# A change to a kernel

A Trainium2 kernel in raw Bass. Each change is traced through the code before it is run; then its result is given, and at the end why.

## The inputs

From the reference program:

~~~python
D_MODEL = 1024
BATCH = 1
SEQ = 512
DEPTH = 2
GRID_W = 64
N_MEM = 256
EPS = 1e-6
POOL_WIDTH = D_MODEL // 2
POOL_GROUPS = 4
POOL_GROUP_W = POOL_WIDTH // POOL_GROUPS
POOL_WINDOWS = (2, 4, 8, 16)
MLA_HEADS = 8
MLA_NOPE = 64
MLA_ROPE = 32
MLA_V = 64
MLA_QK = MLA_NOPE + MLA_ROPE
Q_LORA = D_MODEL // 4
KV_LORA = D_MODEL // 8
ROPE_THETA = 10000.0
Q_BLOCK = 128
W_IN_EVEN = POOL_WIDTH + Q_LORA + KV_LORA + MLA_ROPE
MIX_EVEN = POOL_WIDTH + MLA_HEADS * MLA_V
NA_HEADS = 16
NA_HEAD_DIM = 64
NA_KH = 8
NA_KW = 16
NA_WIDTH = NA_HEADS * NA_HEAD_DIM
MEM_HEADS = 4
MEM_HEAD_DIM = D_MODEL // MEM_HEADS
D_FF = 4 * D_MODEL
CTX_LEN = 256
N_RET_HEADS = 4
RET_HEAD_DIM = 128
N_GLA_HEADS = 4
GLA_KEY_DIM = 64
GLA_VAL_DIM = 128
GLA_GATE_RANK = 16
GLA_GATE_NORM = 16.0
D_FF_2 = 4 * D_MODEL
CHUNK = 64
ROPE_BASE = 10000.0
LN2 = 0.6931471805599453
RET_W = N_RET_HEADS * RET_HEAD_DIM
GLA_K = N_GLA_HEADS * GLA_KEY_DIM
GLA_V = N_GLA_HEADS * GLA_VAL_DIM
MIX_W = RET_W + GLA_V
def setup_inputs(seed=0):
    out = dict(first_inputs(seed))
    for name, value in second_inputs(seed + 1).items():
        if name != "x":
            out[name + "_2"] = value
    return out
def setup_inputs(seed=0):
    import zlib
    import numpy as np
    out = dict(_drawn_inputs(seed))
    spreads = {}
    factors = {'mix_norm_g': 4.163,
     'xattn_norm_g': 8.0,
     'mem_q_g': 8.0,
     'mem_tok_norm_g': 8.0,
     'mem_k_g': 8.0,
     'pool_scale': 4.696,
     'q_lora_g': 8.0,
     'kv_lora_g': 8.0,
     'mla_q_g': 8.0,
     'mla_k_g': 8.0,
     'na_q_g': 8.0,
     'na_k_g': 8.0,
     'na_rpb': 7.082,
     'ctx_2': 2.776,
     'norm1_g_2': 8.0,
     'gla_gate_b_2': 8.0,
     'gla_norm_g_2': 28.604,
     'norm2_g_2': 8.0,
     'final_g_2': 7.203}
    for name, (base, spread) in spreads.items():
        noise = np.random.default_rng([zlib.crc32(name.encode()), seed]).standard_normal(out[name].shape)
        drawn = base * np.exp(spread * noise) if base else spread * noise
        out[name] = jnp.asarray(drawn.astype(out[name].dtype))
    for name, factor in factors.items():
        out[name] = (out[name] * factor).astype(out[name].dtype)
    return out
~~~

## The kernel

This version passes the check below. Parts that the changes do not touch are left out, as marked.

~~~python
from contextlib import ExitStack
import concourse.bass as bass
import numpy as np
from concourse import mybir
F = mybir.dt.float32
R = mybir.dt.float32r
ALU = mybir.AluOpType
ACT = mybir.ActivationFunctionType
AX = mybir.AxisListType.X
EPS = 1e-6
S, C, D = 512, 256, 1024
NEG = -1.0e30
# ... lines 13 to 33 left out
        self.eng, self.ins = eng, ins
    def then_inc(self, *label):
        g = self.eng
        g.n += 1
        if self.ins is not None:
            self.ins.then_inc(g.sem, 1)
        g.name(label, g.sem, g.n)
class Transfer:
    def __init__(self, eng, ins):
        self.eng, self.ins = eng, ins
    def then_inc(self, sem, *label):
        g = self.eng
        g.sent[id(sem)] = g.sent.get(id(sem), 0) + 16
        if self.ins is not None:
            self.ins.then_inc(sem, 16)
        g.name(label, sem, g.sent[id(sem)])
class Engine:
    def __init__(self, e, sem, counts):
        self.e, self.sem, self.counts, self.n, self.seen, self.sent = e, sem, counts, 0, {}, {}
    def name(self, label, sem, value):
        if label:
            assert self.counts.get(label, (sem, value))[1] == value, label
            if self.e is None:
                assert label not in self.counts, label
                self.counts[label] = (sem, value)
    def wait_ge(self, *label):
        if label and self.e is None:
            return
        sem, value = self.counts[label] if label else (self.sem, self.n)
        if self.seen.get(id(sem), 0) < value:
            self.seen[id(sem)] = value
            if self.e is not None:
                self.e.wait_ge(sem, value)
    def matmul(self, o, l, r, start, stop):
        return Issued(self, self.e and self.e.matmul(o, l, r, start=start, stop=stop, skip_group_check=True))
    def transpose(self, o, i, ident):
        return Issued(self, self.e and self.e.transpose(o, i, ident))
    def activation(self, o, i, f, **kw):
        return Issued(self, self.e and self.e.activation(o, i, f, **kw))
# ... lines 73 to 75 left out
    def tensor_tensor(self, o, a, b, op):
        return Issued(self, self.e and self.e.tensor_tensor(o, a, b, op))
    def tensor_scalar(self, o, a, s1, s2, op0, op1=None):
        if op1 is None:
            return Issued(self, self.e and self.e.tensor_scalar(o, a, s1, None, op0))
        return Issued(self, self.e and self.e.tensor_scalar(o, a, s1, s2, op0, op1))
# ... lines 82 to 93 left out
    def dma_start(self, dst, src):
        return Transfer(self, self.e and self.e.dma_start(dst, src))
# ... lines 96 to 99 left out
        self.bank, self.ps, self.t0, self.n, self.opens = bank, ps, t0, n, opens
# ... lines 101 to 107 left out
        self.pairs, self.tiles = [], []
# ... lines 109 to 114 left out
def program(nc, A, out):
    ctx = ExitStack()
    def sem(name):
        return ctx.enter_context(nc.semaphore(name))
    s_pe, s_act, s_dve, s_sp, s_pool = sem("pe_done"), sem("act_done"), sem("dve_done"), sem("sp_done"), sem("pool_done")
# ... lines 120 to 125 stand in the diff
    s_bounce = sem("bounce_written")
    s_mla = sem("mla_tables_landed")
    s_rope, s_kr = sem("rope_landed"), sem("key_rope_landed")
    s_ctx = sem("ctx_landed")
    s_ret = [sem("ret_rope_landed0"), sem("ret_rope_landed1")]
    s_drel = [sem("ret_distance_landed0"), sem("ret_distance_landed1")]
    s_up = [sem("gate_up_landed0"), sem("gate_up_landed1")]
    s_out = sem("out_written")
    s_away, s_back = [sem("x_away0"), sem("x_away1")], [sem("x_back0"), sem("x_back1")]
    s_caway, s_cback = sem("ctx_away"), sem("ctx_back")
    s_gaway = [[sem(f"gates_away{l}{g}") for g in range(2)] for l in range(2)]
    s_gback = [[sem(f"ret_gate_back{l}{h}") for h in range(4)] for l in range(2)]
    s_mback = [sem("gla_gates_back0"), sem("gla_gates_back1")]
# ... lines 139 to 141 left out
    def place(shape, dt=F, offset=None):
        names[0] += 1
        n = int(np.prod(shape[1:])) * 4
        if offset is None:
            offset, at[0] = at[0], at[0] + (n + 31) // 32 * 32
        assert offset + n <= end, (shape, offset, n, end)
        return nc.alloc_sbuf_tensor_at(f"t{names[0]}", shape, dt, offset=offset)
    class Area:
        def __init__(self, base, top=end):
            self.at, self.top = base, top
        def __call__(self, shape, dt=F):
# ... lines 153 to 156 left out
    class AreaPair:
        def __init__(self, a, top, b):
            self.a, self.top, self.b = a, top, b
        def __call__(self, shape, dt=F):
# ... lines 161 to 163 left out
    X = place([128, 8, S])
    YB = at[0]
    Y = place([128, 4096])
# ... lines 167 to 170 left out
    STG = [place([128, 2048]) for _ in range(2)]
    HLbase = [at[0], at[0] + 16384]
    HL = [place([128, 2, 2048], R) for _ in range(2)]
    CST = place([128, CN])
    VEC = place([128, VN])
    MOD = [place([128, 48, 2]) for _ in range(2)]
    GM = place([128, 4, 8])
    SIL = place([128, 8, 2])
    LG = place([128, 48])
    SQ = [place([128, S]) for _ in range(2)]
    RS = [place([128, S]) for _ in range(2)]
# ... lines 182 to 188 stand in the diff
    D1 = DYN + 2 * 8 * (S + C) * 4
    D1S = DYN + 2 * 8 * S * 4
    P = [ctx.enter_context(nc.psum_tensor(f"ps{i}", [128, 512], F)) for i in range(8)]
    def cst(name, rows_=128, cols=None):
        o = COFF[name]
        w = dict(CSTS)[name] if cols is None else cols
        return CST[0:rows_, o:o + w]
    def vec(name, i=0, n=1, rows_=128):
        o = VOFF[name] + i
        return VEC[0:rows_, o:o + n]
# ... lines 199 to 263 left out
    U = Tiles()
    bl = cols(A["w_mem_kv"], range(0, 2048, 256))
    U.kvk = [feat(bl[b], two(b), ctx_only) for b in range(4)]
    U.kvv = [toks(bl[4 + b], [4, 5]) for b in range(4)]
    U.mix_out, U.mq, U.mo, U.ff = {}, {}, {}, {}
# ... lines 269 to 280 left out
        U.mix_out[l] = [feat(i, two(b), lat) for b, i in enumerate(cols(w, q4))]
        U.mq[l] = [feat(i, two(b), lat) for b, i in enumerate(cols(A["w_mem_q"][l], q4))]
        U.mo[l] = [feat(i, two(b), lat) for b, i in enumerate(cols(A["w_mem_o"][l], q4))]
        U.ff[l] = mlp(A["w_ff1"][l], A["w_ff2"][l], lat)
    U.rq, U.rk, U.rv, U.rg, U.gq, U.gk, U.kt, U.gv, U.gg, U.gd, U.out2r, U.out2, U.ff2 = ({} for _ in range(13))
# ... lines 286 to 288 left out
        U.rg[l] = [feat(bl[b], two(b), [s]) for s in segs for b in range(2)]
        U.gg[l] = [feat(bl[2 + b], two(b), segs) for b in range(2)]
        U.gd[l] = feat(bl[4], [0], both, [128])
        U.gk[l] = feat(bl[5], [0, 1], both)
        U.kt[l] = toks(bl[5], list(range(6)))
        U.gq[l] = feat(bl[6], [0, 1], segs)
        U.gv[l] = [toks(bl[7 + b], list(range(6))) for b in range(2)]
        U.rq[l] = [feat(bl[9 + b], two(b), segs) for b in range(2)]
        U.rk[l] = [feat(bl[11 + b], two(b), both) for b in range(2)]
        U.rv[l] = [toks(bl[13 + b], list(range(6))) for b in range(2)]
        setno[0] = 0
        w = A["w_out_2"][l]
        U.out2r[l] = [single(block(w, 0, 4, 512 * b, 512), list(range(4 * b, 4 * b + 4)), segs) for b in range(2)]
        U.out2[l] = [feat(block(w, 4, 4, 0, 512), [0, 1, 2, 3], segs)] + by_stream(block(w, 4, 4, 512, 512), [4, 5, 6, 7], segs)
        U.ff2[l] = mlp(A["w_mlp1_2"][l], A["w_mlp2_2"][l], segs)
    mod_steps = [s for s in range(32) if s % 4 != 1 or s < 5 or s > 21][:24]
# ... lines 305 to 316 left out
    ar = Area(D1)
# ... lines 318 to 322 left out
    ar = Area(D1S)
# ... lines 324 to 327 left out
    E0.R, E0.U, E0.U2 = [ar([128, S + 32]) for _ in range(4)], ar([128, S + 32]), ar([128, S + 32])
    E0.PW, E0.RQ, E0.RQS, E0.NRQ = ar([128, 4, 128]), ar([128, 64]), ar([128, 64]), ar([128, 64])
    ar = Area(pt, pt + 16384)
    E0.CQ, E0.CKV, E0.KR, E0.KSQ, E0.SN = ar([128, 2, S]), ar([128, S]), ar([128, S]), ar([128, S]), ar([128, S])
    E0.WKV = ar([128, 1024])
    ar = Area(HRbase := DYN, D1S)
    E0.QF, E0.KX = ar([128, 8, S]), ar([128, 8, S])
    spare = U.pool[1].i % 2
    E0.SB = [place([128, 4, S], F, HLbase[spare] + 8192 * i) for i in range(2)]
    E0.QROPE = place([128, 2, S], F, STGbase[spare])
    E0.KRR = RS[0]
    ar = Area(D1S)
    O1 = Tiles()
    O1.M = place([128, 2, 8, S], R, ar.at)
    O1.Q, O1.K, O1.V = ar([128, 8, S]), ar([128, 8, S]), ar([128, 4, D])
    O1.SB = [ar([128, 4, 256]) for _ in range(2)]
    O1.PT = [ar([128, 2, S]) for _ in range(2)]
    O1.BT = [ar([128, 272]) for _ in range(2)]
    O1.BE = [ar([128, 512]) for _ in range(2)]
    O1.MASK, O1.RCOL = ar([128, 512]), ar([128, 4])
    O1.EPQ, O1.EPR = (O1.SB[i][:, 0:2, :].rearrange("p a b -> p (a b)") for i in range(2))
    ar = Area(D1S)
    MA = Tiles()
    MA.Q, MA.M = place([128, 8, S], F, ar.at), ar([128, 2, 8, S], R)
    MA.SB = [ar([128, 4, 256]) for _ in range(2)]
    MA.PT = [ar([128, 2, S]) for _ in range(2)]
    def ff_area(T, with_ada):
        ar = Area(DYN + 2 * 8 * T * 4)
        f = Tiles()
        f.HID = [ar([128, 2, 4, T], R) for _ in range(2)]
# ... lines 358 to 366 stand in the diff
    T = S + C
    ar = Area(D1)
    H = Tiles()
    H.Q, H.K, gqk = ar([128, 4, T]), ar([128, 4, T]), ar.at
    H.GQ, H.GK, H.MG = ar([128, 2, T]), ar([128, 2, T]), place([128, 4, T], F, gqk)
    H.RG = [place([128, S], F, ar.at + 2048 * i) for i in range(3)]
    H.KT = ar([128, 6, 256])
    H.GV, H.DT, H.UP, H.DEC = ar([128, 6, 512]), ar([33, T]), ar([33, 512]), ar([128, 2, 12])
    ar = Area(HRbase, D1)
    H.G, H.QD, H.KI = ar([128, 6, 256]), ar([128, 2, T]), ar([128, 2, T])
    H.KE, H.STT, H.O = ar([128, 6, 256]), ar([128, 2, 12, 128]), ar([128, 4, T])
    ar = Area(XB, YB)
    H.V, H.GT = ar([128, 6, 512]), [ar([128, S]) for _ in range(2)]
    ar = Area(YB, YB + 8192)
    H.DR, H.SC = ar([128, XR]), ar([128, S])
    H.RH = place([128, 2, 4, T], R, D1)
    ar = Area(YB + 8192, YB + 16384)
    H.CT, H.GS = ar([128, XR]), [ar([128, 256]) for _ in range(2)]
    ar = Area(D1)
    XN = ar([128, 8, S])
    OT = [ar([128, D]) for _ in range(4)]
# ... lines 388 to 451 left out
    def mixed_units(l):
# ... lines 453 to 458 left out
        for x, u in enumerate(g):
            out_ += [("ret", v) for v in r[y:len(r) * (x + 1) // n]] + [("gla", u)]
            y = min(len(r), len(r) * (x + 1) // n)
            out_ += [("out", ("product" if v[0] == "p" else "add", int(v[1]))) for v in behind.get(u, "").split()]
        return out_
        return out_
# ... lines 465 to 470 stand in the diff
            for label in free[b]:
                pe.wait_ge(*label)
        def weights(u):
# ... lines 474 to 510 left out
        def square_sum(key, bank, n, ks, buf, count=8):
            for k in ks:
# ... lines 513 to 515 left out
                pe.matmul(P[bank][:, 0:n], cst("ones"), buf[k % 2][:, 0:n], k == 0, k == count - 1).then_inc(
                    "sumsq", key, k)
            free[bank] = [("rs", key)]
        def last_sums(key, segs):
            for s, n in segs:
# ... lines 521 to 523 left out
                for k in (6, 7):
                    pe.wait_ge("square", (key, s), k)
                    pe.matmul(P[6 + s][:, 0:n], cst("ones"), (SQ, SQC)[s][k % 2][:, 0:n], False, k == 7).then_inc("sumsq", (key, s), k)
# ... lines 527 to 546 left out
        def head_sum(key, bank, ones_, n, rows_, bufs):
            opening(bank)
            for j, b in enumerate(bufs):
                pe.wait_ge("hsq", key, j)
                pe.matmul(P[bank][0:rows_, 0:n], ones_, SQ[b][0:rows_, 0:n], j == 0, j == len(bufs) - 1).then_inc(
                    "hss", key, j)
            free[bank] = [("rs", key)]
        def attention(key, nh, nk, scores, sc_ready, sbanks, tbanks, vw, vm, dst, sb, pt, prep):
# ... lines 555 to 568 left out
            for h in range(-1, nh + 1):
                for q in range(4):
# ... lines 571 to 580 left out
                    if h > 0 and q < vm:
                        g, m = h - 1, q
                        bk = 4 + (g + m) % 2
                        r0, r1, _ = dst(g, m)
# ... lines 585 to 596 left out
        def project_out(us, x, ready_k, key=None, segs=()):
# ... lines 598 to 602 left out
                stream_by_stream(us[1:], x, ready_k, key, segs)
        def feed_forward(ff, tiles, x, ready_k, key, segs, l=None):
            f1, f2 = ff
            step = [0]
# ... lines 607 to 626 stand in the diff
                    if l is not None and u is f1[0][0]:
                        last_sums(f"ff{l}", [(0, S)])
                    modulate()
            up(0)
# ... lines 631 to 643 left out
        for k in range(8):
            bk = k % 4
            opening(bk)
            for i in range(2):
                ins = pe.transpose(P[bk][:, 128 * i:128 * i + 128], K0.MIN[i][:, 128 * k:128 * k + 128], cst("ident"))
            ins.then_inc("memT", k)
            free[bk] = [("memT_out", k)]
        square_sum(("mem", 0), 6, C, range(8), SQ)
# ... lines 652 to 675 left out
        pe.matmul(P[7][64:96, :], cst("perm96")[64:96, 64:96], E0.KR[64:96, :], True, True).then_inc("krot")
        free[7] = [("krt",)]
# ... lines 678 to 707 left out
        free[6] = [("rs", "mlar")]
# ... lines 709 to 861 left out
        square_sum(("n1_0", 1), 7, C, range(8), SQC)
        for l in range(2):
            hybrid_tensor(pe, l, feature, tokens, square_sum, opening, free, normed, project_out, feed_forward)
        for i in range(4):
            for part in range(2):
                bk = 2 * (i % 2) + part
                opening(bk)
                for k in range(4):
                    kk = 4 * part + k
                    pe.wait_ge("nlo", "fin", kk, 0)
                    ins = pe.transpose(P[bk][:, 128 * k:128 * k + 128], XN[:, kk, 128 * i:128 * i + 128], cst("ident"))
                ins.then_inc("outT", i, part)
                free[bk] = [("out_part", i, part)]
    def hybrid_tensor(pe, l, feature, tokens, square_sum, opening, free, normed, project_out, feed_forward):
        nkey, segs, tasks = f"n1_{l}", segs_of(l), ret_tasks(l)
        x = normed(nkey)
        def turn(m):
# ... lines 879 to 883 left out
            pe.wait_ge("ret_rope", l)
            pe.matmul(P[bk][:, :], cst("perm2d"), src, True, True).then_inc("rot", l, m)
            free[bk] = [("rotv", l, m)]
# ... lines 887 to 892 stand in the diff
        for u in U.gv[l]:
            tokens(u, HR2, x)
        for b, u in enumerate(U.rq[l] + U.rk[l]):
# ... lines 896 to 920 left out
        def values(y):
# ... lines 922 to 926 left out
            pe.matmul(P[ob][:, 0:n], H.V[:, i, 128 * h:128 * h + 128], SQ[y % 2][:, 0:n], first, last).then_inc("rpv", l, y)
            if last:
                free[ob] = [("fcopy", l, h, int(q0 > 0))]
        def ret(u):
# ... lines 931 to 936 left out
            elif u[0] == "mean":
# ... lines 938 to 941 left out
                pe.matmul(P[bk][:, 0:n], cst("ones"), TMP[z][:, 0:n], True, True).then_inc("fmean", l, h, z)
                free[bk] = [("fcentre", l, h, z)]
            elif u[0] == "var":
# ... lines 945 to 948 left out
                pe.matmul(P[bk][:, 0:n], cst("ones"), RS[z][:, 0:n], True, True).then_inc("sumsq", ("fin", l, h, z), 0)
# ... lines 950 to 1058 left out
    def scalar(act):
        done = [-1]
# ... lines 1061 to 1118 left out
        def early_root(key, s, n, bank=None):
# ... lines 1120 to 1123 left out
        def norm(key, streams, hr, hr_free, cols=None, only=(0, 1), middle={}):
# ... lines 1125 to 1158 left out
        def raise_tile(key, gain, k, after, cols=None):
            act.wait_ge(*after)
            if cols is None:
                act.activation(HR1[:, 0, k, :], X[:, k, :], ACT.Copy, scale=vec(gain, k)).then_inc("nhi", key, k, 0)
            else:
# ... lines 1164 to 1166 left out
                act.activation(v, X[:, k, :], ACT.Copy, scale=vec(gain, k)).then_inc("nv", key, k, 0)
                act.wait_ge("nv", key, k, 0)
                act.activation(blocked(HR1[:, 0, k, :]), cols(v), ACT.Copy).then_inc("nhi", key, k, 0)
        def attention(key, nh, nk, sbanks, tbanks, scale, biased, vm, dst, out_hr, sb, pt, prep):
            kts = nk // 128
            def copies(h, c):
                for x in range(c * kts, c * kts + kts):
                    kt, qt = x // 4, x % 4
                    if qt == 3:
# ... lines 1176 to 1178 left out
                        act.activation(pt[h % 2][:, kt, :], P[tbanks[(h * kts + kt) % len(tbanks)]][:, :], ACT.Copy).then_inc(
                            "pt", key, h, kt)
            for h in range(-1, nh + 1):
                for q in range(4):
# ... lines 1183 to 1196 left out
                    if h > 0 and q < vm:
# ... lines 1198 to 1200 left out
                        act.activation(out_hr[r0:r1, 0, k, 0:S], P[4 + (g + m) % 2][r0:r1, :], ACT.Copy).then_inc(
# ... lines 1202 to 1208 left out
        def project_out(us, key, streams, gain=None):
# ... lines 1210 to 1216 left out
                        square_of(key, v.s, dst, n, t.m, ("ev", u.n, t.m, z))
                        if v.s == 1 and t.m == 5:
                            early_root(key, 0, S)
# ... lines 1220 to 1225 stand in the diff
                if l is not None and s - 1 in mod_steps:
                    b = mod_steps.index(s - 1)
# ... lines 1228 to 1239 stand in the diff
                        act.wait_ge("ev", u.n, t.m, 0)
                        act.activation(TMP[x][:, :], TMP[x][:, :], ACT.Square).then_inc("sqr", key, j, t.m, 0)
                        if j >= 2:
                            act.wait_ge(*whole(f2[j - 2][1]))
                        act.wait_ge("sqr", key, j, t.m, 0)
                        act.activation(tiles.HID[j % 2][:, 0, t.m, :], TMP[x][:, :], ACT.Copy).then_inc("hidden_hi", key, j, t.m, 0)
            def up(j):
                if l is not None:
                    return up_late(j)
                for u in f1[j]:
                    start(u)
                    for t in u.tiles:
                        for z, v in enumerate(t.views):
# ... lines 1253 to 1265 left out
                            act.activation(hid, tb, ACT.Copy).then_inc("hidden_hi", key, j, t.m, v.s)
                            tmp_free[x] = ("hidden", key, j, t.m, v.s)
            tmp_free = {x: ("nlo", nkey, 7, len(streams) - 1) if l is None else None for x in range(2)}
            up(0)
            for j in range(8):
                if j < 7:
# ... lines 1272 to 1277 stand in the diff
                    if j == 7:
                        if l is not None:
                            rs_free[0] = ("ev", f1[7][1].n, 3, 0)
# ... lines 1281 to 1289 left out
        for k in range(0, 8, 2):
            act.wait_ge("memT", k)
            act.activation(K0.MT[:, k, :], P[k % 4][:, 0:C], ACT.Copy).then_inc("memT_out", k)
        act.wait_ge("eps")
        squares_of(("mem", 0), SQ, K0.MT, C, range(8), lambda k: ("memT_out", k))
# ... lines 1295 to 1301 stand in the diff
        act.wait_ge("lg_1m")
        act.activation(LG[:, 32:48], LG[:, 16:32], ACT.Ln).then_inc("lg_ln")
        for b, u in enumerate(U.kvk):
# ... lines 1305 to 1307 left out
            act.activation(X[:, k, :], P[6][:, :], ACT.Copy).then_inc("xT_out", k)
# ... lines 1309 to 1311 left out
        for b, u in enumerate(U.kvv):
            start(u)
            squares_of(("mix0", 0), SQ, X, S, two(b), lambda k: ("xT_out", k))
            if b == 0:
                head_root(("mk", 3), P[6][:, 0:C], 0, 1.0 / 256, 1, ("hn", ("mk", 3), 1))
            if b % 2:
                for t in u.tiles:
                    act.wait_ge(*ready(u, t))
                    act.activation(memV[:, t.m - 4, 256 * b:256 * b + 256], t.views[0].ps, ACT.Copy).then_inc("ev", u.n, t.m, 0)
# ... lines 1321 to 1325 left out
        act.activation(E0.KR[64:96, :], u.tiles[1].views[0].ps[96:128, :], ACT.Copy).then_inc("ev", u.n, 7, 0)
# ... lines 1327 to 1333 left out
        def pool_in(u):
            act.wait_ge("pads")
            for t in u.tiles:
                act.wait_ge(*ready(u, t))
                act.activation(E0.R[t.m][:, 16:16 + S], t.views[0].ps, ACT.Copy).then_inc("ev", u.n, t.m, 0)
# ... lines 1339 to 1341 left out
        for x, (kind, n) in enumerate(latent):
# ... lines 1343 to 1346 left out
            if kind == "k":
                for a in range(2):
                    act.activation(E0.KX[64 * a:64 * a + 64, 2 * n + a, :], ps[64 * a:64 * a + 64, :], ACT.Copy).then_inc("kx", n, a)
# ... lines 1350 to 1355 left out
        for i in (0, 2):
            act.wait_ge("val", i)
            act.activation(E0.V[:, i, :], P[latent_banks[i]][:, :], ACT.Copy).then_inc("val_out", i)
        def copies(h, kt):
# ... lines 1360 to 1362 left out
            act.activation(E0.PT[h % 2][:, kt, :], P[3 + kt % 2][:, :], ACT.Copy).then_inc("pt", h, kt)
# ... lines 1364 to 1473 left out
    def hybrid_scalar(act, l, start, square, sq_free, rs_free, roots, norm, project_out, feed_forward, early_root):
# ... lines 1475 to 1523 left out
        def ret(u):
# ... lines 1525 to 1551 left out
            elif u[0] == "half":
# ... lines 1553 to 1555 left out
                act.activation(H.RH[:, 0, h, t0:t0 + n], H.K[:, h, t0:t0 + n], ACT.Copy).then_inc("chi", l, h, z)
# ... lines 1557 to 1560 left out
        def gla(u):
# ... lines 1562 to 1586 left out
            elif u[0] == "sum":
                x = u[1]
                if x < len(sums):
# ... lines 1590 to 1595 left out
                    act.activation(SQ[x % 2][:, 0:n], H.O[:, h, t0:t0 + n], ACT.Square).then_inc("square", ("gla", l), x)
                if 0 < x <= len(sums):
# ... lines 1598 to 1601 left out
                    act.wait_ge("sumsq", ("gla", l), y)
# ... lines 1603 to 1606 left out
                    act.activation(SQ[y % 2][:, 0:n], g, ACT.Square, scale=1.0 / 16).then_inc("guess2", ("gla", l, y))
                if x >= 2:
                    gla_high(x - 2)
        def gla_high(x):
# ... lines 1611 to 1613 left out
            act.activation(HR2[:, 0, 4 + h, t0:t0 + n], H.MG[:, h, t0:t0 + n], ACT.Copy, scale=-1.0).then_inc("chi", l, 4 + h, z)
# ... lines 1615 to 1619 left out
        streams = [(X, S), (CX, C)][:len(segs)]
        project_out(U.out2[l], f"n2_{l}", streams)
        norm(f"n2_{l}", [(P[6 + s], n, (0, S)[s], lambda k, s=s: MOD[l][:, 24 + k, s:s + 1]) for s, (_, n) in enumerate(streams)],
             HR2, [whole(U.out2[l][-1])], middle={3: lambda: start(U.ff2[l][0][0][0])} | (
# ... lines 1624 to 1629 stand in the diff
            while done[0] < min(upto, len(blocks) - 1):
                done[0] += 1
                i = done[0]
                for h in range(2):
                    w = slice(1024 * h, 1024 * h + 1024)
                    dve.wait_ge("hi", i, h)
                    dve.tensor_tensor(HL[i % 2][:, 1, w], STG[i % 2][:, w], HL[i % 2][:, 0, w].bitcast(F),
                                      ALU.subtract).then_inc("lo", i, h)
        def start(u):
            convert(u.i + 1)
        def newton_begin(items, inv_n):
            for (key, ps, r) in items:
                dve.wait_ge("ln", key)
                dve.tensor_scalar(ps, ps, inv_n, EPS, ALU.mult, ALU.add).then_inc("mean", key)
        def newton_end(items):
            for (key, ps, r) in items:
# ... lines 1646 to 1651 left out
                dve.scalar_tensor_tensor(r, ps, 1.5, r, ALU.add, ALU.mult).then_inc("rs", key)
# ... lines 1653 to 1661 left out
        def norm(key, streams, hr, lo_free=(), cols=None, only=(0, 1), between=None):
            seq = [(k, s) for s in range(len(streams)) if s in only for k in range(8)]
            def low(x):
# ... lines 1665 to 1668 left out
                if cols is not None:
                    dve.tensor_tensor(blocked(lo), by_columns(v), blocked(hi.bitcast(F)), ALU.subtract).then_inc("nlo", key, k, s)
                elif sh is None:
                    dve.tensor_tensor(lo, v, hi.bitcast(F), ALU.subtract).then_inc("nlo", key, k, s)
                else:
                    dve.scalar_tensor_tensor(lo, v, sh(k), hi.bitcast(F), ALU.add, ALU.subtract).then_inc("nlo", key, k, s)
# ... lines 1675 to 1697 left out
        def scaled_begin(key, ps, inv_n, extra, last):
            dve.wait_ge("hss", key, last)
            dve.scalar_tensor_tensor(ps, ps, inv_n, extra, ALU.mult, ALU.add).then_inc("mean", key)
# ... lines 1701 to 1705 left out
        def lower_tile(key, gain, k, cols=None):
            o, h = HR1[:, 1, k, :], HR1[:, 0, k, :].bitcast(F)
            dve.wait_ge("nhi", key, k, 0)
            if cols is None:
                dve.scalar_tensor_tensor(o, X[:, k, :], vec(gain, k), h, ALU.mult, ALU.subtract).then_inc("nlo", key, k, 0)
            else:
                dve.tensor_tensor(blocked(o), cols(TMP[k % 2][:, :]), blocked(h), ALU.subtract).then_inc("nlo", key, k, 0)
        def attention(key, nh, nk, sbanks, scale, bias, vm, dst, out_hr, sb, prep, biased_by=None):
# ... lines 1714 to 1722 left out
            for h in range(-1, nh + 1):
                if h + 1 == nh:
                    divide(nh - 1, 3)
                for q in range(4):
                    if h + 1 < nh:
# ... lines 1728 to 1731 left out
                        if bias:
# ... lines 1733 to 1736 left out
                            dve.scalar_tensor_tensor(o.rearrange("p (a b) -> p a b", b=64), ps.rearrange("p (a b) -> p a b", b=64),
                                                     scale, biased_by(g, q), ALU.mult, ALU.add).then_inc("sfree", key, g, q)
# ... lines 1739 to 1747 left out
                    if h > 0 and q < vm:
# ... lines 1749 to 1751 left out
                        dve.tensor_tensor(out_hr[r0:r1, 1, k, 0:S], P[4 + (g + m) % 2][r0:r1, :],
                                          out_hr[r0:r1, 0, k, 0:S].bitcast(F), ALU.subtract).then_inc("ol", key, g, m)
                    prep(h, q)
                prep(h, 4)
        def add_to(u, streams, after=None, gain=None, tiles=None):
            for t in u.tiles if tiles is None else tiles:
                dve.wait_ge(*ready(u, t))
                for z, v in enumerate(t.views):
# ... lines 1760 to 1762 left out
                    if gain is None:
                        dve.tensor_tensor(dst, v.ps, dst, ALU.add).then_inc("ev", u.n, t.m, z)
                    else:
                        dve.scalar_tensor_tensor(dst, v.ps, gain(t.m, v.s), dst, ALU.mult, ALU.add).then_inc("ev", u.n, t.m, z)
# ... lines 1767 to 1776 left out
        def feed_forward(ff, tiles, key, streams, l=None, gain=None):
            f1, f2 = ff
            step = [0]
            at_t = [0]
            def sums_low():
# ... lines 1782 to 1803 stand in the diff
                    acc = tiles.ACC[s % 2]
                    dve.wait_ge("ada", l, s)
                    dve.wait_ge("sil")
                    for kk in range(8):
                        for c in range(2):
# ... lines 1809 to 1811 left out
                            else:
                                dve.wait_ge(*(("macc0", l, s, c) if kk == 1 else ("maccp", l, s, kk - 1, c)))
                                ins = dve.scalar_tensor_tensor(o, w, x, o, ALU.mult, ALU.add)
# ... lines 1815 to 1818 left out
            def up(j):
                for u in f1[j]:
                    start(u)
                    first = l is not None and u is f1[0][0]
                    if first:
                        modulate()
                        newton([((f"ff{l}", 0), P[6][:, :], RS[0][:, :])], 1.0 / D)
                    if l is not None:
                        for x, t in enumerate(u.tiles):
                            dve.wait_ge(*ready(u, t))
                            dve.wait_ge("rs", (f"ff{l}", 0))
# ... lines 1830 to 1838 left out
                    for t in u.tiles:
                        for z, v in enumerate(t.views):
# ... lines 1841 to 1844 left out
                            dve.tensor_tensor(hid[:, 1, t.m, v.t0:v.t0 + v.n], TMP[x][:, 0:v.n],
                                              hid[:, 0, t.m, v.t0:v.t0 + v.n].bitcast(F), ALU.subtract).then_inc(
# ... lines 1847 to 1988 left out
        project_out(U.mix_out[0], [(X, S)], key="xat0", norm_gain="xat_g0")
# ... lines 1990 to 2019 left out
        for b, u in enumerate(U.na_qk):
# ... lines 2021 to 2028 left out
            if b == 0:
# ... lines 2030 to 2043 left out
                dve.scalar_tensor_tensor(r, ps, 1.5, r, ALU.add, ALU.mult).then_inc()
# ... lines 2045 to 2068 left out
        for h in range(-1, 17):
            if h == 15:
                divide(15, 3)
            for q in range(4):
# ... lines 2073 to 2083 left out
                if h > 0 and q == 1:
# ... lines 2085 to 2087 left out
                    dve.tensor_tensor(by_columns(O1.M[r0:r0 + 64, 1, g // 2, :]), blocked(P[4 + g % 2][r0:r0 + 64, :]),
                                      by_columns(O1.M[r0:r0 + 64, 0, g // 2, :].bitcast(F)), ALU.subtract).then_inc("ol", "na", g)
        project_out(U.mix_out[1], [(X, S)], key="xat1", norm_gain="xat_g1")
        memory_attention(1)
        banks = [2, 5] + [t.views[0].bank for t in U.ff[1][1][7][1].pairs[0]]
# ... lines 2093 to 2096 left out
        early_newton("n1_0", 0, S)
# ... lines 2098 to 2102 left out
        for k in range(8):
            dve.scalar_tensor_tensor(XN[:, k, :], X[:, k, :], vec("fin_g", k), RS[0][:, :], ALU.mult, ALU.mult).then_inc(
                "nlo", "fin", k, 0)
        for i in range(4):
            dve.wait_ge("outT", i, 1)
            dve.tensor_copy(OT[i][:, 512:1024], P[2 * (i % 2) + 1][:, :]).then_inc("out_part", i, 1)
# ... lines 2109 to 2115 stand in the diff
                    "gm", l, which, c)
            dve.wait_ge("gm", l, which, 1)
        hr_free = [whole(U.ff[1][1][7][1]) if l == 0 else whole(U.ff2[0][1][7][-1])]
        modulation(0, f"n1_g{l}")
# ... lines 2120 to 2123 left out
        norm(nkey, [(P[6], S, 0, X, lambda k: GM[:, 0, k:k + 1], lambda k: MOD[l][:, k, 0:1]),
                    (P[7], C, S, CX, lambda k: GM[:, 1, k:k + 1], lambda k: MOD[l][:, k, 1:2])], HR2, hr_free, between=next_weights)
        def turned(m):
# ... lines 2127 to 2132 left out
            dve.tensor_tensor(x, x, v, ALU.add).then_inc("turned", l, m)
# ... lines 2134 to 2138 left out
                    dve.tensor_copy(dst[:, t.m, 256 * b:256 * b + 256], t.views[0].ps).then_inc("ev", u.n, t.m, 0)
        for u in U.rg[l] + U.gg[l]:
            start(u)
        dve.memset(H.DT[32:33, :], 1.0).then_inc("gate_ones", l)
# ... lines 2143 to 2148 stand in the diff
                dve.tensor_copy(H.GK[:, t.m, v.t0:v.t0 + v.n], v.ps).then_inc("ev", u.n, t.m, z)
        even_tokens(U.kt[l], H.KT, 0)
        start(U.gq[l])
        for b, u in enumerate(U.gv[l]):
# ... lines 2153 to 2176 left out
        def ret(u):
# ... lines 2178 to 2186 left out
            elif u[0] == "task" and u[1] < len(tasks):
# ... lines 2188 to 2192 left out
                if q0 == 0 and i >= 4:
# ... lines 2194 to 2196 left out
                    dve.tensor_tensor(a[:, 0:n], H.CT[:, x1:x1 + n], H.CT[:, x2:x2 + n], ALU.add).then_inc()
# ... lines 2198 to 2205 left out
            elif u[0] == "mean":
# ... lines 2207 to 2210 left out
                dve.scalar_tensor_tensor(v, P[ret_bank(l, u)][:, 0:n], -1.0 / 128, v, ALU.mult, ALU.add).then_inc("fcentre", l, h, z)
            elif u[0] == "end":
# ... lines 2213 to 2217 left out
                dve.scalar_tensor_tensor(y, P[ret_bank(l, ("var", h, z))][:, 0:n], 128 * EPS, y, ALU.add, ALU.mult).then_inc(
# ... lines 2219 to 2372 left out
    def gpsimd(pl):
# ... lines 2374 to 2392 left out
        for m in range(4):
            pl.wait_ge("ev", U.pool[m // 2].n, m, 0)
            a, b, c = E0.R[m], E0.U, E0.U2
            lo, hi, step = 8, 8 + S + 15, 1
# ... lines 2397 to 2441 left out
        for l in range(2):
# ... lines 2443 to 2481 left out
                pl.wait_ge("fdone", l, 3, len(segs) - 1)
                pl.dma_start(CX, A["c_away"].rearrange("p (k t) -> p k t", k=8)).then_inc(s_cback, "c_back", l)
            add_squares(f"n2_{l}", [n for _, n in segs])
# ... lines 2485 to 2498 stand in the diff
        sp.dma_start(K0.MIN[0][:, :], A["mem"][0, 0:128, :]).then_inc(s_first)
        sp.dma_start(K0.MIN[1][:, :], A["mem"][0, 128:256, :]).then_inc(s_first, "mem_in")
        sp.dma_start(VEC[:, :], A["vec"]).then_inc(s_vecs, "vec_in")
        stream(1)
        for i in range(4):
            sp.dma_start(K0.XIN[i][:, :], A["x"][0, 128 * i:128 * i + 128, :]).then_inc(s_x, "x_in", i)
        sp.wait_ge("zeros")
        b = A["bounce"]
        sp.dma_start(b[0:128].rearrange("(a n) -> a n", a=1), ZB[0:1, :]).then_inc(s_bounce)
        sp.dma_start(b[128 + RPB:256 + RPB].rearrange("(a n) -> a n", a=1), ZB[0:1, :]).then_inc(s_bounce)
        for h in range(0, 16, 4):
            sp.dma_start(b[128 + 29760 * h:128 + 29760 * (h + 4)].rearrange("(h c n) -> h c n", h=4, c=64),
                         bass.AP(A["na_rpb"].tensor, 465 * h, [[465, 4], [0, 64], [1, 465]])).then_inc(s_bounce, "bounce", h)
        before(U.kvv[3])
        sp.wait_ge(*whole(U.kvv[3]))
        sp.dma_start(E0.INV[:, :, :], A["poolinv"]).then_inc(s_mla)
        sp.dma_start(E0.PW[:, :, :], A["pool_w"][0].rearrange("g c d -> c g d")).then_inc(s_mla)
        sp.dma_start(E0.WQ[:, :, :], rows(A["w_uqx"])).then_inc(s_mla)
        sp.dma_start(E0.SN[64:96, :], A["sin32"]).then_inc(s_mla)
        sp.dma_start(E0.WKV[:, :], A["w_ukvx"]).then_inc(s_mla, "mla_weights")
        before(U.pool[1])
        sp.wait_ge("lo", U.pool[1].i, 1)
        sp.dma_start(E0.QROPE[:, :, :], A["qrope"]).then_inc(s_rope, "qrope")
        sp.wait_ge("krr")
        sp.wait_ge(*whole(U.pool[1]))
# ... lines 2524 to 2530 left out
        sp.wait_ge("qf", 7)
        before(U.ff[0][1][7][1])
        sp.wait_ge(*whole(U.ff[0][1][7][1]))
        sp.dma_start(O1.MASK[:, :], A["namask"]).then_inc(s_mask, "mask_in")
        sp.wait_ge("bounce", 12)
        for h in range(16):
            if h == 2:
                before(U.mix_out[1][0])
            if h >= 2:
                sp.wait_ge("bias", h - 2, 1)
# ... lines 2541 to 2548 left out
        for i in range(2):
            sp.dma_start(CIN[i][:, :], A["ctx_2"][0, 128 * i:128 * i + 128, :]).then_inc(s_ctx, "ctx_in", i)
        before(U.ff[1][1][7][1])
        sp.wait_ge(*whole(U.ff[1][1][7][1]))
        for l in range(2):
            if l == 1:
                before(U.ff2[0][1][7][-1])
                sp.wait_ge(*whole(U.ff2[0][1][7][-1]))
            sp.dma_start(H.CT[:, 0:S], A["cos2d"]).then_inc(s_ret[l])
            sp.dma_start(H.CT[:, S:2 * S], A["sin2d"]).then_inc(s_ret[l], "ret_rope", l)
            sp.dma_start(H.UP[:, :], A[f"up{l}"]).then_inc(s_up[l], "gate_up", l)
            before(U.gk[l])
            sp.wait_ge(*(("c_away", l) if l == 0 else ("nv", f"n1_{l}", 7, 1)))
            sp.dma_start(H.DR[:, :], A["drel"]).then_inc(s_drel[l], "ret_distance", l)
        stream(len(blocks))
        for i in range(4):
            for part in range(2):
                sp.wait_ge("out_part", i, part)
            sp.dma_start(out[0, 128 * i:128 * i + 128, :], OT[i][:, :]).then_inc(s_out, "stored", i)
        sp.wait_ge("stored", 3)
# ... lines 2569 to 2571 left out
    with nc.Block() as blk:
        @blk.sync
        def _(e):
            sync(Engine(e, s_sp, counts))
        @blk.tensor
        def _(e):
            tensor(Engine(e, s_pe, counts))
        @blk.scalar
        def _(e):
            scalar(Engine(e, s_act, counts))
        @blk.vector
        def _(e):
            vector(Engine(e, s_dve, counts))
        @blk.gpsimd
        def _(e):
# ... lines 2587 to 2621 left out
    cl, key = (i // 64 * 8 + i % 8)[:, None], np.arange(256) // 64 * 8 + np.arange(256) % 8
# ... lines 2623 to 2633 left out
    ar = (row[None, :] * fr[:, None]).astype(f4).astype(np.float64)
# ... lines 2635 to 2647 left out
def lay_out(inputs):
# ... lines 2649 to 2659 left out
    g, gk, one = a["mla_q_g"][0], a["mla_k_g"][0], np.ones(64, np.float32)
# ... lines 2661 to 2669 left out
    arrays["vec"] = np.ascontiguousarray(np.concatenate([v[n] for n, _ in VECS], 1))
# ... lines 2671 to 2683 left out
        arrays[n] = np.ascontiguousarray(x)
    return arrays
def build(nc, arrays):
# ... lines 2687 to 2692 stand in the diff
def kernel(**inputs):
    import concourse.bacc as bacc
    from concourse.bass_utils import run_bass_kernel_spmd
# ... lines 2696 to 2700 left out
~~~

## The check

Each version is built for the chip and then run in the instruction-level simulator with its race detector on. The run must end, and the outputs must be finite and agree with the reference within bounds. A version can fail by a data race, a semaphore race, a deadlock, NaN or inf, wrong values, a read of memory that it has not written, or a refusal by the build. The simulator fills memory that was never written with NaN and refuses most reads of bytes that still belong to an earlier tile. The race detector takes semaphore waits and drains, with what follows from them, as order. Queue order serves between TensorE's matmuls and transposes, except in the row-tile case below; on another engine it does not order a compute instruction's write after an earlier compute instruction's read, whatever the distance. It also counts as data races, when nothing orders them, two engines on one PSUM bank and 32-partition quadrant, reads included; two matmuls from different row tiles of one tiling mode into one bank and quadrant; and two Pool instructions in which different Q7 cores both read or both write the same 16 partitions, the cores being counted from each operand's start partition. A wait on an engine's compute instruction covers its earlier compute instructions. Most reads of SBUF or PSUM bytes last written under another tensor's name are refused, padding included.

## Change 1, to the kernel above

~~~diff
--- before.py
+++ after.py
@@ -120,6 +120,7 @@
     s_stage = [sem("weights_landed0"), sem("weights_landed1")]
     s_ada = [sem("ada_landed0"), sem("ada_landed1")]
     s_bias = [sem("bias_landed0"), sem("bias_landed1")]
+    s_row, s_mod = [sem("mod_row_away0"), sem("mod_row_away1")], sem("mod_landed")
     s_mask = sem("mask_landed")
     s_first = sem("consts_mem_landed")
     s_vecs, s_x = sem("vectors_landed"), sem("x_landed")
@@ -182,7 +183,6 @@
     TMP = [place([128, S]) for _ in range(2)]
     ST4 = [place([128, 4]) for _ in range(8)]
     EP = place([128, 1])
-    ONES = place([128, 2], R)
     DYN = at[0]
     HR2 = place([128, 2, 8, S + C], R, DYN)
     HR1 = place([128, 2, 8, S], R, DYN)
@@ -358,9 +358,11 @@
         if with_ada:
             f.ADA = [ar([128, 2048]) for _ in range(2)]
             f.ACC = [ar([128, 2, 256]) for _ in range(2)]
-            f.ACH = [ar([128, 2, 2, 256], R) for _ in range(2)]
+            f.ACH = [ar([128, 2, 512], R) for _ in range(2)]
+            f.ROW = [ar([1, 512]) for _ in range(2)]
         return f
     FF1, FF2 = ff_area(S, True), ff_area(S + C, False)
+    FF1.ONES = place([128, 128], R, D1 + 57344)
     SQC = [place([128, C], F, D1 + b) for b in (57344, 60544)]
     ar = Area(D1)
     CIN = [place([128, D], F, D1 + 49152 + 4096 * i) for i in range(2)]
@@ -465,6 +467,11 @@
     latent = [x for j in range(4) for x in (("k", j), ("q", 2 * j), ("q", 2 * j + 1))]
     latent_banks = (2, 5, 0, 1, 3, 4)
     squares = (SQ[0], SQ[1], TMP[0], TMP[1])
+    def mod_turn(pe, l, bk):
+        pe.wait_ge("mod_in", l)
+        for y in range(4):
+            ins = pe.transpose(P[bk][:, 24 * y:24 * y + 24], SQ[1][0:24, 128 * y:128 * y + 128], cst("ident")[0:24, 0:24])
+        ins.then_inc("modT", l)
     def tensor(pe):
         free = {b: [] for b in range(8)}
         def opening(b):
@@ -607,20 +614,20 @@
             def modulate():
                 s = step[0]
                 step[0] += 1
+                if l == 1 and s == 5:
+                    opening(6)
+                    mod_turn(pe, 0, 6)
+                    free[6] = [("mod", 0, 3)]
                 if l is None or s - 2 not in mod_steps:
                     return
                 b = mod_steps.index(s - 2)
+                opening(7)
+                pe.wait_ge("ones_r", l)
+                pe.wait_ge("mhi", l, b)
+                pe.matmul(P[7][:, :], tiles.ONES[:, :], tiles.ACH[b % 2][:, 0, :], True, False)
                 pe.wait_ge("mlo", l, b)
-                pe.wait_ge("ones_r")
-                opening(7)
-                for m in range(2):
-                    for c in range(2):
-                        y = 4 * m + 2 * c
-                        for half in range(2):
-                            ins = pe.matmul(P[7][:, y:y + 2], tiles.ACH[b % 2][:, half, c, 128 * m:128 * m + 128], ONES[:, :],
-                                            half == 0, half == 1)
-                ins.then_inc("mps", l, b)
-                free[7] = [("mod", l, b)]
+                pe.matmul(P[7][:, :], tiles.ONES[:, :], tiles.ACH[b % 2][:, 1, :], False, True).then_inc("mps", l, b)
+                free[7] = [("mrow", l, b)]
             def up(j):
                 for u in f1[j]:
                     feature(u, x, ready_k)
@@ -887,6 +894,10 @@
         for u in U.rg[l] + U.gg[l]:
             feature(u, HR2, x)
         feature(U.gd[l], HR2, x)
+        if l == 0:
+            opening(7)
+            mod_turn(pe, 1, 7)
+            free[7] = [("mod", 1, 3)]
         feature(U.gk[l], HR2, x)
         tokens(U.kt[l], HR2, x)
         feature(U.gq[l], HR2, x)
@@ -1220,6 +1231,16 @@
         def feed_forward(ff, tiles, nkey, key, segs, streams, l=None):
             f1, f2 = ff
             at_t, step = [0], [0]
+            if l is not None:
+                act.activation(tiles.ONES[:, :], cst("ones"), ACT.Copy).then_inc("ones_r", l)
+            def sums_row():
+                s = step[0]
+                if l is not None and s - 3 in mod_steps:
+                    b = mod_steps.index(s - 3)
+                    act.wait_ge("mps", l, b)
+                    if b >= 2:
+                        act.wait_ge("row_away", l, b - 2)
+                    act.activation(tiles.ROW[b % 2][:, :], P[7][0:1, :], ACT.Copy).then_inc("mrow", l, b)
             def sums_high():
                 s = step[0]
                 step[0] += 1
@@ -1228,12 +1249,14 @@
                     act.wait_ge("macc", l, b, 1)
                     if b >= 2:
                         act.wait_ge("mps", l, b - 2)
-                    act.activation(tiles.ACH[b % 2][:, 0, :, :], tiles.ACC[b % 2][:, :, :], ACT.Copy).then_inc("mhi", l, b)
+                    act.activation(tiles.ACH[b % 2][:, 0, :], tiles.ACC[b % 2][:, :, :].rearrange("p c n -> p (c n)"),
+                                   ACT.Copy).then_inc("mhi", l, b)
             def up_late(j):
                 for u in f1[j]:
                     start(u)
                     if u is f1[0][0]:
                         roots([((nkey, 0), P[6][:, :], 128, 0, ("sumsq", (nkey, 0), 7))], 1.0 / D)
+                    sums_row()
                     convert(u.i + 2)
                     sums_high()
                     for x, t in enumerate(u.tiles):
@@ -1272,6 +1295,7 @@
                     up(j + 1)
                 for b, u in enumerate(f2[j]):
                     start(u)
+                    sums_row()
                     if l is not None and j < 7:
                         convert(u.i + 2)
                     sums_high()
@@ -1295,7 +1319,6 @@
         convert(0)
         act.wait_ge("vec_in")
         norm("mem", [(P[6], C, S, None)], HR2, [])
-        act.activation(ONES[:, :], cst("ones", 128, 2), ACT.Copy).then_inc("ones_r")
         act.activation(SIL[:, :, :], vec("cvec", 0, 16).rearrange("p (k c) -> p k c", c=2), ACT.Silu).then_inc("sil")
         act.exp_ln_tables()
         act.activation(LG[:, 0:16], vec("decay", 0, 16), ACT.Exp).then_inc("lg_exp")
@@ -1624,6 +1647,12 @@
                  {5: lambda: early_root(f"n2_{l}", 1, C)} if l == 0 else {}))
         feed_forward(U.ff2[l], FF2, f"n2_{l}", "n1_1" if l == 0 else "fin", [n for _, n in segs], streams)
     RANGES = ((640, 1152), (256, 640), (1152, 1408), (0, 256))
+    def mod_columns(dve, l, bk):
+        dve.wait_ge("modT", l)
+        for y in range(4):
+            c, m = y // 2, y % 2
+            dve.tensor_tensor(MOD[l][:, m::2, c], P[bk][:, 24 * y:24 * y + 24], vec(f"ada_b{l}", 0, 48)[:, m::2], ALU.add).then_inc(
+                "mod", l, y)
     def vector(dve):
         done = [-1]
         def convert(upto):
@@ -1782,22 +1811,13 @@
                 if l is not None and step[0] - 1 in mod_steps:
                     b = mod_steps.index(step[0] - 1)
                     dve.wait_ge("mhi", l, b)
-                    dve.tensor_tensor(tiles.ACH[b % 2][:, 1, :, :], tiles.ACC[b % 2][:, :, :],
-                                      tiles.ACH[b % 2][:, 0, :, :].bitcast(F), ALU.subtract).then_inc("mlo", l, b)
+                    dve.tensor_tensor(tiles.ACH[b % 2][:, 1, :], tiles.ACC[b % 2][:, :, :].rearrange("p c n -> p (c n)"),
+                                      tiles.ACH[b % 2][:, 0, :].bitcast(F), ALU.subtract).then_inc("mlo", l, b)
             def modulate():
                 s = step[0]
                 step[0] += 1
-                if l is not None and s - 2 in mod_steps:
-                    b = mod_steps.index(s - 2)
-                    dve.wait_ge("mps", l, b)
-                    for m in range(2):
-                        k = 2 * b + m
-                        ps = P[7][:, 4 * m:4 * m + 4].rearrange("p (c a) -> p c a", a=2)[:, :, 0]
-                        ins = dve.tensor_scalar(MOD[l][:, k, :], ps, vec(f"ada_b{l}", k), None, ALU.add)
-                        if m == 0:
-                            ins.then_inc()
-                        else:
-                            ins.then_inc("mod", l, b)
+                if l == 1 and s == 6:
+                    mod_columns(dve, 0, 6)
                 if l is not None and s in mod_steps:
                     s = mod_steps.index(s)
                     wv = tiles.ADA[s % 2][:, :].rearrange("p (k n) -> p k n", k=8)
@@ -2109,7 +2129,7 @@
     def hybrid_vector(dve, l, start, newton, norm, add_to, project_out, feed_forward):
         nkey, segs, tasks = f"n1_{l}", segs_of(l), ret_tasks(l)
         def modulation(which, name):
-            dve.wait_ge("mod", l, 23)
+            dve.wait_ge("mod", l, 3)
             o = 24 * which
             for c in range(2):
                 dve.scalar_tensor_tensor(GM[:, c, :], MOD[l][:, o + 8:o + 16, c], 1.0, vec(name, 0, 8), ALU.add, ALU.mult).then_inc(
@@ -2143,6 +2163,8 @@
         start(U.gd[l])
         u = U.gk[l]
         start(u)
+        if l == 0:
+            mod_columns(dve, 1, 7)
         for t in u.tiles:
             dve.wait_ge(*ready(u, t))
             for z, v in enumerate(t.views):
@@ -2485,14 +2507,28 @@
             add_squares("n1_1" if l == 0 else "fin", [n for _, n in segs])
     def sync(sp):
         done = [-1]
+        rows_at = {U.ff[l][0][0][0].i + s + 6: (l, b) for l in range(2) for b, s in enumerate(mod_steps)}
+        rows_back = {U.ff[1][0][0][0].i + 6: (0, ("ff1", 0)), U.gg[0][1].i: (1, ("n1_0", 0))}
+        def row_out(l, b):
+            sp.wait_ge("mrow", l, b)
+            sp.dma_start(A["mod_rows"][l, b:b + 1, :], FF1.ROW[b % 2][:, :]).then_inc(s_row[b % 2], "row_away", l, b)
+        def row_in(l, key):
+            sp.wait_ge("row_away", l, 22)
+            sp.wait_ge("row_away", l, 23)
+            sp.wait_ge("sumsq", key, 7)
+            sp.dma_start(SQ[1][0:24, :], A["mod_rows"][l]).then_inc(s_mod, "mod_in", l)
         def stream(upto):
             while done[0] < min(upto, len(blocks) - 1):
+                if done[0] in rows_back:
+                    row_in(*rows_back[done[0]])
                 done[0] += 1
                 i = done[0]
                 src, kc, n = blocks[i]
                 if i >= 2:
                     sp.wait_ge("lo", i - 2, 1)
                 sp.dma_start(STG[i % 2][:, 0:kc * n].rearrange("p (k n) -> p k n", k=kc), src).then_inc(s_stage[i % 2], "landed", i)
+                if done[0] in rows_at:
+                    row_out(*rows_at[done[0]])
         def before(u):
             stream(u.i + 1)
         sp.dma_start(CST[:, :], A["cst"]).then_inc(s_first)
@@ -2687,6 +2723,7 @@
     A = {n: nc.dram_tensor(f"in_{n}", x.shape, F, kind="ExternalInput").ap() for n, x in arrays.items()}
     for name, n in (("x_away", 4096), ("c_away", 2048), ("gates_away", 6144)):
         A[name] = nc.dram_tensor(name, (128, n), F).ap()
+    A["mod_rows"] = nc.dram_tensor("mod_rows", (2, 24, 512), F).ap()
     A["bounce"] = nc.dram_tensor("bounce", (16 * 64 * 465 + 256,), F).ap()
     out = nc.dram_tensor("out_0", (1, S, D), F, kind="ExternalOutput").ap()
     program(nc, A, out)
~~~

### Trace

1. The diff in order.
 - Semaphores: `s_row` (two) and `s_mod` are new.
 - The 8-byte `ONES`, padded to 32, goes, so DYN falls by 32.
 - `ff_area`: ACH becomes [128,2,512], and ROW, two [1,512] tiles, is new. `FF1.ONES` is [128,128] at D1+57344.
 - `mod_turn`: four PE transposes of SQ[1][0:24] into one bank.
 - PE `modulate`: two ones-matmuls into bank 7, freed by `mrow`. At l=1, step 5, it turns layer 0 into bank 6.
 - Hybrid PE: turns layer 1 into bank 7 before `gk`.
 - ACT: writes ONES per layer. `sums_row` copies P[7] partition 0 to ROW. `sums_high` is reshaped.
 - DVE: `mod_columns` replaces the old MOD evacuation, and `modulation` waits on `mod`,l,3.
 - SP: `row_out` and `row_in` inside `stream`. A DRAM tensor `mod_rows` is new.

2. Operand legality. ONES is stationary at 128 columns and ACH moves 512 columns, so the output is 512 fp32, one 2 KiB bank. Both are float32r, written by ACT or DVE as before. The transpose takes 24 partitions and 128 columns and gives [128,24]; four of them fill 96 columns of one bank. DVE takes one PSUM tensor and one SBUF tensor. All are legal.

3. Is the column mapping right? ACC is (c, 256), so a row holds c*256+m*128+p. Slice y has c=y//2 and m=y%2, and partition b of `mod_rows` becomes column b. The write goes to `MOD[l][:, m::2, c]`, k=2b+m, the same k as the removed `k = 2 * b + m`. The bias slice has the same stride. The values agree.

4. Trips. `mod_steps` is 0-4, 6-8, 10-12, 14-16, 18-20, 22-28: 5+3+3+3+3+7=24, the last being s=28. PE issues b=23 at step 30 and ACT's `sums_row` at step 31. An FF has 8*2+8*2=32 steps, 0 to 31, so the last row is copied in its last unit. Bank 7: PE's `opening(7)` waits `mrow` of b-1, and ACT reads after `mps`. That closes the bank.

5. ONES bytes. Let DYN=0, D1S=32768, D1=49152. HID ends at 65536, ADA at 81920, ACC at 86016, ACH at 94208, ROW at 98304. ONES is 106496 to 107008, clear of CIN (98304 to 106496). It overlies O1.V (98304 to 114688) and SQC[0]. ACT writes ONES at the head of `feed_forward`, after the attention that used V, and PE waits `ones_r`. The lines that order the SQC writes after the last ONES read are left out.

6. Can `row_in` hang in layer 1's FF? Let j0 be its first block. `rows_back` fires at done=j0+6, after block j0+6, which needs `lo` of j0+4. `row_out(1,0)` needs `mrow`,1,0 from ACT step 3, which needs PE step 2. `row_in` needs `sumsq` from unit j0. PE step 5 then waits for `mod_in`. None of these needs block j0+7, so there is no cycle. DVE at step 6 waits `modT`, given at PE step 5.

7. Who orders the end of a ROW read? Inside one layer, ACT waits `row_away`,l,b-2 for b>=2. At b=23 that covers row 21. Rows 22 and 23 are waited for only in `row_in`. For layer 0 that is at block j0+6 of layer 1's FF, far later.

8. What writes those bytes in between? With i0 the first block of layer 0's FF, row 22 leaves after block i0+33 and row 23 after block i0+34, since the key is `i + s + 6` with s=27 and 28. The FF's blocks end at i0+31, so both DMAs are issued while layer 1's neighbourhood projection streams. O1 from D1S: M ends at 65536, Q at 81920, K at 98304. `O1.K[:, 6, :]` is 94208 to 96256, exactly ROW[0], and `O1.K[:, 7, :]` is ROW[1]. The projection evacuates into those bytes on partition 0.

9. Is there a path from the DMA's completion to those writes? After `whole(U.ff[0][1][7][1])` SP waits for `bounce`, `bias` and, in `stream`, `lo` and `mrow`; none of these is `row_away`. The units' weights come through `landed` on `s_stage`, another semaphore. SP issues a later weight load after the row DMA, but the Trainium skill's DMA page says completion is not FIFO per issuing engine. So the DMA read of `ROW[0]` and `ROW[1]` and the engine writes of `O1.K` have no `row_away` wait for rows 22 and 23 between them. The evacuation lines themselves are left out, but the printed diff puts no `row_away` wait before them.

10. The layer-1 counterpart: H.GV (92160 to 104448) also covers ROW. `row_in(1, ...)` stands at block `U.gg[0][1].i`, waits for rows 22 and 23, and gates later weight loads ahead of `gv`. That side is ordered, which makes the layer-0 gap stand out.

11. Semaphore values. Layer 0 brings `s_row[0]` to 12*16=192 at row 22. At done=j0+6 the loop body issues `row_out(1,0)` first, raising it towards 208; only the next trip runs `row_in`, whose wait is for 192. Nothing has waited for row 22 by then, so increments of two unordered DMAs can meet that wait. ACT's write of ROW[0] for (1,0) also skips the wait, because b<2. This is a semaphore race, but later in the program than step 8. `s_row[1]` is clean, as (1,1) follows the `row_in` wait.

12. SQ[1] as landing area: `row_in` waits `sumsq` 7, so PE's reads are over. PE reads the rows after `mod_in`. That closes it for the printed users.

13. Weighing. Arithmetic, banks and progress hold. The first expected fault is the write of O1.K[6] and O1.K[7] over ROW while the DMA reads of rows 22 and 23 of layer 0 have no completion wait. The semaphore race on `s_row[0]` comes later. The forecast is a data race. The remaining doubt is whether an unseen wait covers that path.

Verdict before the run: it fails with a data race (chance of passing: 14 in 100).

### Result

The version failed with a semaphore race.

~~~text
SemaphoreRace: SP (I-488) waits for semaphore $111 mod_row_away0 >= 192, which can be met by SP (I-381) (incremented it to 192) and also by SP (I-485) (incremented it to 208): on hardware the wait may pass after either.
~~~

## Trying a fix

Step 11 found it: `row_in(0, ...)` waits for 12*16=192 on `mod_row_away0` (I-488), the count row 22 (I-381) gives, after `row_out(1,0)` (I-485) can already raise it to 208. Waiting right after row 23 of each layer also closes step 9's gap over `O1.K`.

~~~diff
--- before.py
+++ after.py
@@ -2513,7 +2513,8 @@
             sp.wait_ge("mrow", l, b)
             sp.dma_start(A["mod_rows"][l, b:b + 1, :], FF1.ROW[b % 2][:, :]).then_inc(s_row[b % 2], "row_away", l, b)
+            if b == 23:
+                sp.wait_ge("row_away", l, 22)
+                sp.wait_ge("row_away", l, 23)
         def row_in(l, key):
-            sp.wait_ge("row_away", l, 22)
-            sp.wait_ge("row_away", l, 23)
             sp.wait_ge("sumsq", key, 7)
             sp.dma_start(SQ[1][0:24, :], A["mod_rows"][l]).then_inc(s_mod, "mod_in", l)
~~~

Both waits now precede every layer 1 row DMA in SP's order, so 208 comes after the wait for 192. Blocks issued after i0+34 carry the order through `landed` to the likely later writes of `O1.K[:, 6, :]` and `O1.K[:, 7, :]`. The DMAs waited for are already issued, so no cycle arises. The doubt is a second fault at left-out lines, such as the `SQC` or `SQ[1]` reuse. Chance of passing: 72 in 100.

The patched version passed the check.

The pass confirms that moving the waits cures the reported race; the patched version was not run on a chip. "closes step 9's gap over `O1.K`" is false: `O1.M` is placed without advancing the area, so `O1.K` is 49152 to 65536 and shares no byte with ROW. `O1.PT[1]` does. The patch makes SP await row 23 before its next weight block, giving up that overlap; layer 1's waits already came before their `row_in`.

## Why change 1 failed

The rule is in the Trainium skill's DMA page: when two DMAs in flight share a semaphore, the later one's engine completions can fill the count that was meant for the earlier one. Before the change there were no row transfers: the sums reached MOD through PSUM.

The trace in hindsight. Step 11 derived the reported race exactly, but step 13 ranked it behind a data race whose addresses are wrong.

Step 8 let `O1.M` advance the area. The code has `O1.M = place([128, 2, 8, S], R, ar.at)`, which does not, so Q is 32768 to 49152, K 49152 to 65536 and V 65536 to 81920. K never touches ROW at 94208 to 98304. `O1.PT[1]` does. So the writes of K in step 9 are no fault.

Step 5 fails with it: ONES (106496 to 107008) lies over the last 128 bytes of `O1.MASK` and over `O1.RCOL`, not over V.

The patched version leaves these placements and the `b >= 2` guard unchanged. It does put the end of the ROW reads before every weight load that SP issues later, and so before work that needs those loads. The printed lines do not show the writes of `O1.PT[1]`, so for them that order is likely, not shown.

Redoing the area sum would have removed K, leaving step 11 as the only fault shown in full by printed lines.

To carry over. When DMA transfers alternate on shared semaphores, check for each wait that the next transfer on that semaphore is ordered after the wait, or after the completions that the wait counts, and include the order inside one loop trip. When summing an area, separate `place(..., ar.at)`, which does not advance it, from `ar(...)`, which does.
